# A change to a kernel

A Trainium2 kernel in raw Bass. Each change is traced through the code before it is run; then its result is given, and at the end why.

## The inputs

From the reference program:

~~~python
D_MODEL = 1024
BATCH = 1
SEQ = 1024
DEPTH = 1
HEAD_DIM = 64
ATTN_HEADS_PER_GROUP = 8
DILATED_GROUPS = ((128, 1), (512, 4), (2048, 16))
N_GROUPS = 3
ATTN_WIDTH = ATTN_HEADS_PER_GROUP * HEAD_DIM
N_ATTN_HEADS = N_GROUPS * ATTN_HEADS_PER_GROUP
QBLOCK = 128
N_BUCKETS = 32
MAX_DISTANCE = 2048
RWKV_HEADS = 8
RWKV_HEAD_SIZE = 64
RWKV_WIDTH = RWKV_HEADS * RWKV_HEAD_SIZE
DECAY_LORA = 64
AAA_LORA = 64
GN_EPS = 64e-5
RMS_EPS = 1e-6
QKV_COLS = 3 * N_GROUPS * ATTN_WIDTH
OFF_ATTN_GATE = QKV_COLS
OFF_RWKV = OFF_ATTN_GATE + ATTN_WIDTH
RWKV_SHIFT_COLS = 3 * RWKV_WIDTH + DECAY_LORA + AAA_LORA
OFF_RWKV_GATE = OFF_RWKV + RWKV_SHIFT_COLS
OFF_MERGE = OFF_RWKV_GATE + RWKV_WIDTH
IN_COLS = OFF_MERGE + 2 * D_MODEL
DEPTH_2 = 2
N_A_LAYERS = DEPTH_2 // 2
N_B_LAYERS = DEPTH_2 - N_A_LAYERS
CHUNK = 128
A_WIDTH = 2 * D_MODEL
A_GROUPS = 8
A_GROUP_CH = A_WIDTH // A_GROUPS
N_Q_HEADS = D_MODEL // HEAD_DIM
N_KV_HEADS = 4
Q_PER_KV = N_Q_HEADS // N_KV_HEADS
def setup_inputs(seed=0):
    out = dict(first_inputs(seed))
    for name, value in second_inputs(seed + 1).items():
        if name != "x":
            out[name + "_2"] = value
    return out
def setup_inputs(seed=0):
    import zlib
    import numpy as np
    out = dict(_drawn_inputs(seed))
    spreads = {}
    factors = {'rwkv_ln_b': 5.25, 'a_ln_g_2': 2.926, 'a_ln_b_2': 6.997}
    for name, (base, spread) in spreads.items():
        noise = np.random.default_rng([zlib.crc32(name.encode()), seed]).standard_normal(out[name].shape)
        drawn = base * np.exp(spread * noise) if base else spread * noise
        out[name] = __import__('jax').numpy.asarray(drawn.astype(out[name].dtype))
    for name, factor in factors.items():
        out[name] = (out[name] * factor).astype(out[name].dtype)
    return out
~~~

## The kernel

This version passes the check below. Parts that the changes do not touch are left out, as marked.

~~~python
from contextlib import ExitStack
import math
import numpy as np
import concourse.bass as bass
from concourse import mybir
F32 = mybir.dt.float32
F32R = mybir.dt.float32r
ALU = mybir.AluOpType
ACT = mybir.ActivationFunctionType
P = 128
T = 1024
D = 1024
HALF = 512
KT = D // P
PAIRS = 4
GROUPS = 3
DILATION = (1, 4, 16)
ATTN = 512
C = 64
NCH = T // C
# ... lines 21 to 30 left out
def shape_constants():
# ... lines 32 to 34 left out
    ident = np.eye(P)
    blocks = (r[:, None] // C == r[None, :] // C)
    ones = np.ones((P, P))
    centre = ident - blocks / C
# ... lines 39 to 50 left out
    packed = np.concatenate([np.asarray(x, np.float32) for x in (ident, blocks, ones, centre, strict, incl, *levels, ident2, causal, far, *pick)], axis=1)
    return packed
def bias_tiles(rel_bias):
    q, c = np.arange(P)[:, None], np.arange(2 * P)[None, :]
    rel = P + q - c
    tiles = np.empty((PAIRS, GROUPS, P, 2, 2 * P), rel_bias.dtype)
    for g, dil in enumerate(DILATION):
# ... lines 58 to 64 left out
        for p in range(PAIRS):
            for hh in range(2):
                tiles[p, g, :, hh, :] = np.where(ok, rel_bias[:, 8 * g + 2 * p + hh][bucket], rel_bias.dtype.type(-FAR))
    return tiles.reshape(PAIRS * GROUPS, P, 2, 2 * P)
# ... lines 69 to 79 left out
def build(nc, d, out):
    ctx = ExitStack()
    with ctx:
        base = (nc.sbuf_base + 255) // 256 * 256
        def at(name, kb, shape, dt=F32):
            n = int(np.prod(shape[1:])) * 4
            assert kb * KB + n <= 207 * KB + 512, (name, kb, n)
            return nc.alloc_sbuf_tensor_at(name, list(shape), dt, offset=base + int(kb * KB))
# ... lines 88 to 90 left out
        S2 = nc.alloc_psum_tensor("scores", [P, 2 * HALF], F32)
        PT2 = nc.alloc_psum_tensor("probs_t", [P, 2 * HALF], F32)
        PV = nc.alloc_psum_tensor("weighted", [P, HALF], F32)
        MB = nc.alloc_psum_tensor("max_rows", [P, HALF], F32)
        setup_bank = (S2[:, 0:HALF], S2[:, HALF:], PT2[:, 0:HALF], PT2[:, HALF:])
# ... lines 96 to 100 left out
        ident = cst[:, 0:128]
# ... lines 102 to 110 left out
        stat = at("stats", 24 + 6.5, [P, 384])
# ... lines 112 to 118 left out
        less_mix = stat[:, 16:29]
# ... lines 120 to 128 left out
        bias_t = at("bias_tile", 160, [P, 2, 2, 256])
        negl = at("neg_logits", 164, [P, 4, 256])
        prob = at("prob", 168, [P, 4, 256])
        ptsb = at("prob_t_sb", 172, [P, 4, 256])
# ... lines 133 to 139 stand in the diff
        rw_den = at("rows_den", 194, [34, GROUPS, HALF])
        rw_one = at("rows_best", 200, [34, HALF])
        weight = [at("weight_rows", 96, [P, GROUPS, HALF], F32R)] * (PAIRS - 1) + [at("weight_rows_last", 146, [P, GROUPS, HALF], F32R)]
        mixed_r = [at(f"mixed_{i}", kb, [P, T]) for i, kb in enumerate((128, 136, 132, 140))]
        negm = stat[:, 64:80]
        upw = at("lora_up", 205.5, [P, 512])
# ... lines 146 to 148 left out
        AM = at("a_mats", 128, [P, 2, NCH, 3, C])
# ... lines 150 to 152 left out
        reset = at("chunk_reset", 201, [P, T])
# ... lines 154 to 166 left out
        e_end = stat[:, 96:112]
# ... lines 168 to 204 left out
        den2 = stat[:, 352:368].rearrange("p (b x) -> p b x", b=2)
# ... lines 206 to 214 left out
        row_sq, row_var = stat[:, 128:144], stat[:, 144:152]
        oA_d = nc.dram_tensor("attn_out_scratch", (PAIRS, P, T), F32).ap()
# ... lines 217 to 223 left out
        for p in range(PAIRS):
# ... lines 225 to 234 left out
        for p in range(PAIRS):
            U_SIDE.append(len(units))
            last = p == PAIRS - 1
# ... lines 238 to 315 left out
        SIDE = [side_plan(p) for p in range(PAIRS)]
        quads = [(p, g, t) for p in range(PAIRS) for g in range(GROUPS) for t in range(4)]
        slot_of = {20 * p + 6 * g + 7 + t: c for c, (p, g, t) in enumerate(quads)}
        quad = [(i, i // 2, i % 2) for i in range(4)]
        pairwise = (quad[0], quad[2], quad[1], quad[3])
        v_slot = {20 * p + 6 * g + 7: 3 * p + g for p in range(PAIRS) for g in range(GROUPS)}
        A_SLOTS = 20 * PAIRS
# ... lines 323 to 326 left out
        A_END = 20 * PAIRS + 8
        LAST = PAIRS - 1
        stat_slots = {20 * p + 23 + j: [(p, j)] for p in range(LAST) for j in range(4)}
        stat_slots.update({20 * LAST + 23: [(LAST, 0), (LAST, 1)], 20 * LAST + 24: [(LAST, 2), (LAST, 3)]})
        best_slots = {20 * p + (27 if p < LAST else 25): p for p in range(PAIRS)}
        den_slots = {20 * p + (28 if p < LAST else 26): p for p in range(PAIRS)}
        weight_slots = {20 * p + (29 if p < LAST else 26): p for p in range(PAIRS)}
# ... lines 334 to 339 stand in the diff
        def runs(first):
            if first[0] == first[1]:
                return [(slice(0, 4), first[0])]
            return [(slice(i, 4, 2), b0) for i, b0 in enumerate(first)]
# ... lines 344 to 359 left out
        def E(name):
            if name not in made:
                made[name] = sem(name)
            return made[name]
# ... lines 364 to 375 left out
        def _(sp):
# ... lines 377 to 380 left out
            for u in range(2, U_END):
                name, src, nk = units[u]
                sp.wait_ge(E("w_split"), u - 1)
                dst = raw[:, u % 2, 0:nk, :]
                if u >= U_BO:
                    dst = raw[:, u % 2].rearrange("p k c -> p (k c)").rearrange("p (k n) -> p k n", k=2)
                sp.dma_start(dst, src).then_inc(w_raw[u % 2], 16)
                if u < U_R and u % 10 in (2, 5, 8):
                    gi = 3 * (u // 10) + u % 10 // 3
                    if gi >= 2:
                        sp.wait_ge(E("ttr_done"), 4 * (gi - 1))
# ... lines 392 to 397 left out
        def _(pool):
# ... lines 399 to 401 left out
            for u in range(U_END):
# ... lines 403 to 431 left out
                for p in range(PAIRS - 1):
# ... lines 433 to 439 left out
        def _(pe):
# ... lines 441 to 463 left out
            def h_tiles(hf):
                pe.wait_ge(E("x_scaled"), 4 * hf + 4)
                for f in range(8 * hf, 8 * hf + 8):
                    if f - 3 > 0:
                        pe.wait_ge(E("h1_lo"), f - 3)
                    for i in range(4):
                        m = pe.transpose(setup_bank[f % 4][:, i * P:(i + 1) * P], xt[:, 4 * hf + i, f % 8 * P:(f % 8 + 1) * P], ident)
                    m.then_inc(E("x_tr"), 1)
            def v_rows(gi):
# ... lines 473 to 477 left out
                for t in range(2):
                    for i in range(4):
                        m = pe.transpose(PT2[:, (4 * t + i) * P:(4 * t + i + 1) * P], vT[:, (4 * t + i) * P:(4 * t + i + 1) * P], ident)
                    m.then_inc(E("v_tr"), 1)
            def scores(c):
                p, g, t = quads[c]
# ... lines 484 to 486 left out
                if c > 0:
                    pe.wait_ge(E("ttr_done"), c)
                for i, hh, ti in pairwise:
# ... lines 490 to 492 left out
                    m = pe.matmul(S2[:, i * 256 + b0 * P:i * 256 + 256], qT[rows, gi % 2, n * P:n * P + P],
                                  kT[rows, gi % 2, (n - 1 + b0) * P:(n + 1) * P], start=True, stop=True)
                m.then_inc(E("s_full"), 1)
            def transposes(c):
                p, g, t = quads[c]
# ... lines 498 to 501 left out
                for i, hh, ti in quad:
                    for b in key_blocks(g, 2 * t + ti):
                        m = pe.transpose(PT2[:, i * 256 + b * P:i * 256 + b * P + P], prob[:, i, b * P:b * P + P], ident)
                m.then_inc(E("pt_full"), 1)
            def weighted(c):
                p, g, t = quads[c]
# ... lines 508 to 510 left out
                for ti in range(2):
                    n = 2 * t + ti
                    bs = key_blocks(g, n)
                    for b in bs:
                        for hh in range(2):
                            rows = slice(64 * hh, 64 * hh + 64)
                            i = 2 * hh + ti
                            m = pe.matmul(PV[rows, ti * P:ti * P + P], vrows[:, (3 * p + g) % 2, n - 1 + b, rows], ptsb[:, i, b * P:b * P + P],
                                          start=b == bs[0], stop=b == 1)
                m.then_inc(E("pv_full"), 1)
            def stat_rows(p, j):
# ... lines 522 to 531 stand in the diff
                pe.wait_ge(E("w_low"), p + 1)
                if 6 * p + b > 0:
                    pe.wait_ge(E("blended"), 6 * p + b)
                pe.matmul(MB[:], pick[:, th * P:th * P + P], weight[p][:, g, :], start=True, stop=True).then_inc(E("w_spread"), 1)
# ... lines 536 to 561 left out
            def spread(dst, col, done):
                for n in range(8):
                    for hh, r in enumerate(rows2):
                        m = pe.matmul(dst[r, n * P:n * P + P], stat[:, col + 2 * n + hh:col + 2 * n + hh + 1].to_broadcast([P, C]), ident, start=True, stop=True)
                m.then_inc(E(done), 1)
            def head_sums(src, done):
                for n in range(8):
                    m = pe.matmul(PV[:, 2 * n:2 * n + 2], src[:, n * P:n * P + P], blocks[:, 0:P:C], start=True, stop=True)
                m.then_inc(E(done), 1)
# ... lines 571 to 576 stand in the diff
                    pe.wait_ge(E("y_sq"), p)
                if p > 0:
                    pe.wait_ge(E("y_normed"), p)
                for h in range(2):
                    ma = pe.matmul(PT2[:, halves[h]], upw[64:128, p * P:p * P + P], lora[64:128, halves[h]], start=True, stop=True)
                    mw = pe.matmul(S2[:, halves[h]], upw[0:64, p * P:p * P + P], lora[0:64, halves[h]], start=True, stop=True)
                ma.then_inc(E("a_full"), 1)
                mw.then_inc(E("lw_full"), 1)
                if p == 0:
                    for b in range(6):
                        spread_weight(LAST, b)
# ... lines 588 to 590 left out
                    pe.wait_ge(E("blended"), 6 * PAIRS)
# ... lines 592 to 594 left out
                head_sums(ksq, "knorm_full")
                side(p, "norm")
                pe.wait_ge(E("lw_tanh"), p + 1)
                pe.wait_ge(E("kinv"), p + 1)
                spread(S2, 112, "kinv_full")
# ... lines 600 to 607 left out
                def products(cq):
                    for i in range(8):
                        for hh, r in enumerate(rows2):
                            c = 8 * cq + i
                            m = pe.matmul((S2, PT2)[hh][:, i * P:i * P + P], BK[r, c, :, :], AM[r, hh, c, 0:3:2, :], start=True, stop=True)
# ... lines 613 to 615 left out
                for f in range(4):
                    if 4 * p + f - 1 > 0:
                        pe.wait_ge(E("bk_rows"), 4 * p + f - 1)
                    for i in range(4):
                        m = pe.transpose((PV, MB)[f % 2][:, i * P:i * P + P], BK[:, 4 * f + i, :, :], ident)
# ... lines 621 to 627 left out
                for f in range(5):
# ... lines 629 to 633 left out
                    for w in range(4 * f, min(4 * f + 4, 17)):
                        m = pe.transpose((PV, MB)[f % 2][:, (w % 4) * P:(w % 4) * P + P], vpad[:, C * w:C * w + P], ident)
# ... lines 636 to 645 left out
                for lv in range(1, 6):
                    pe.wait_ge(E("a_level"), 6 * p + lv + 1)
                    for hf in range(2):
                        pe.wait_ge(E("inv_sb"), 12 * p + 2 * lv - 1 + hf)
                        for c in chunk_half[hf]:
                            for r in rows2:
                                m = pe.matmul(S2[r, c * C:c * C + C], AmT[r, lv % 2, c, :], Tm[r, c, :], start=True, stop=True)
                        m.then_inc(E("invx_full"), 1)
                        side(p, f"inv{4 * lv - 2 + hf}")
                    for hf in range(2):
# ... lines 656 to 660 left out
                        for c in chunk_half[hf]:
                            for r in rows2:
                                m = pe.matmul(S2[r, c * C:c * C + C], Xs[r, c, :], TT[r, c, :], start=True, stop=True)
# ... lines 664 to 668 left out
                for c in range(NCH):
                    n = NCH * p + c
                    pe.wait_ge(E("state"), n + 1)
                    for hh, r in enumerate(rows2):
                        m = pe.matmul(PV[r, 0:C], AM[:, hh, c, 0, :], SV[:, hh, 0, c, :], start=True, stop=True)
# ... lines 674 to 676 left out
                    for hh, r in enumerate(rows2):
                        m = pe.matmul(MB[r, 0:C], TT[r, c, :], xs[r, :], start=True, stop=True)
# ... lines 679 to 686 left out
                    for hh, r in enumerate(rows2):
                        o = S2[r, c * C:c * C + C]
                        pe.matmul(o, SV[:, hh, 0, c, :], AM[:, hh, c, 2, :], start=True, stop=False)
                        m = pe.matmul(o, SV[:, hh, 1, c, :], AM[:, hh, c, 1, :], start=False, stop=True)
# ... lines 691 to 693 left out
                if p < PAIRS - 1:
# ... lines 695 to 699 left out
                if p < PAIRS - 1:
# ... lines 701 to 703 left out
                if p < PAIRS - 1:
                    side(p + 1, "pre2")
                pe.wait_ge(E("y_rstd"), p + 1)
                spread(S2, 128, "y_rstd_full")
                if p < PAIRS - 1:
# ... lines 709 to 715 left out
            def sum_tile(buf, start, stop_):
                for i in range(8):
                    m = pe.matmul(PV[:, i:i + 1], buf[:, i * P:i * P + P], ones[:, 0:1], start=start and i == 0, stop=stop_ and i == 7)
# ... lines 719 to 816 left out
            def scores2(c):
# ... lines 818 to 820 left out
                pe.wait_ge(E("ttr_done"), len(quads) + c)
# ... lines 822 to 828 left out
            def transposes2(c):
                t = c % 4
                pe.wait_ge(E("pn_done"), c + 1)
                pe.wait_ge(E("pt_done"), len(quads) + c)
# ... lines 833 to 836 left out
            def weighted2(c):
                i, t = c // 4, c % 4
                pe.wait_ge(E("pt_done"), len(quads) + c + 1)
                pe.wait_ge(E("pv_free"), len(quads) + c)
# ... lines 841 to 870 left out
            acc = (MB[:], S2[:, 0:HALF], S2[:, HALF:], PT2[:, 0:HALF], PT2[:, HALF:], PV[:], G[0][:], G[1][:])
# ... lines 872 to 882 left out
            def bank_free(n):
                if n == 0:
                    pe.wait_ge(E("x3_sb"), 17)
                elif n < 3:
                    pe.wait_ge(E("ttr_done"), len(quads) + 4 * QP)
                elif n < 5:
                    pe.wait_ge(E("pt_done"), len(quads) + 4 * QP)
                elif n == 5:
                    pe.wait_ge(E("pv_free"), len(quads) + 4 * QP)
# ... lines 892 to 913 left out
        def _(dve):
            V = Own(dve, E("dve_chain"))
            v = nc.vector
            def mean_squares(hf):
                for i in (4 * hf + 1, 4 * hf + 3):
                    dve.wait_ge(E(f"load_{i}"), 16)
                    V(v.tensor_tensor_reduce(out=sq1[:], in0=xt[:, i, :], in1=xt[:, i, :], scale=1.0, scalar=0.0, op0=ALU.mult, op1=ALU.add,
                                             accum_out=stat[:, i:i + 1]))
                dve.wait_ge(E("squares"), 2 * hf + 2)
                V(v.tensor_scalar(stat[:, 8 + 4 * hf:12 + 4 * hf], stat[:, 4 * hf:4 * hf + 4], 1.0 / D, EPS, ALU.mult, ALU.add), E("mean_sq0"))
            def scale_rows(hf):
                cols = stat[:, 8 + 4 * hf:12 + 4 * hf]
                dve.wait_ge(E("sqrt0"), hf + 1)
                V(v.reciprocal(cols, cols))
                for i in range(4):
                    V(v.tensor_scalar(xt[:, 4 * hf + i, :], xt[:, 4 * hf + i, :], cols[:, i:i + 1], None, ALU.mult), E("x_scaled"))
            def h_low(hf):
                dst = slice(HALF * hf, HALF * hf + HALF)
                for k in range(8):
                    dve.wait_ge(E("h1_hi"), 8 * hf + k + 1)
                    dve.wait_ge(E("prm_in"), 32)
                    V(v.scalar_tensor_tensor(h1lo[:, k, dst], setup_bank[k % 4], gain["pre_norm_gain"][:, k:k + 1],
                                             h1hi[:, k, dst].bitcast(F32), ALU.mult, ALU.subtract), E("h1_lo"))
# ... lines 937 to 946 left out
            def biased(c):
                p, g, t = quads[c]
# ... lines 949 to 955 left out
                for i, hh, ti in quad:
# ... lines 957 to 959 left out
                    V(v.tensor_tensor_reduce(out=negl[:, i, lo:256], in0=S2[:, i * 256 + lo:i * 256 + 256], in1=bias_t[:, gi % 2, hh, lo:256],
                                             scale=-1.0, scalar=3e38, op0=ALU.add, op1=ALU.min, accum_out=st_max[:, n, col:col + 1]),
                      E("ttr_done") if i == 3 else None)
            def collect(c):
                p, g, t = quads[c]
                dve.wait_ge(E("pv_full"), c + 1)
                if c % 12 == 0 and p >= 2:
                    dve.wait_ge(E("oa_out"), 16 * (p - 1))
                V(v.tensor_copy(natural(numer[p % 2][:, g:g + 1, :], g, t), permuted(PV[:, 0:256].unsqueeze(1), g)), E("pv_free"))
            def best_of(p):
                dve.wait_ge(E("stat_in"), 4 * p + 4)
# ... lines 971 to 973 left out
            def den_of(p):
# ... lines 975 to 978 left out
                V(v.reciprocal(rw_one[:], rw_one[:]))
            def weight_of(p):
                V(v.tensor_tensor(rw_max[:], rw_max[:], rw_one[:].unsqueeze(1).to_broadcast([34, GROUPS, HALF]), ALU.mult), E("w_rows"))
            def weight_low(p):
                dve.wait_ge(E("w_high"), p + 1)
                V(v.tensor_tensor(weight[p][64:98], rw_max[:], weight[p][0:34].bitcast(F32), ALU.subtract), E("w_low"))
            def blend(p, b):
                th, g = b // 3, b % 3
                hs = slice(HALF * th, HALF * th + HALF)
                num = numer[p % 2]
                dve.wait_ge(E("w_spread"), 6 * p + b + 1)
                V(v.tensor_tensor(num[:, g, hs], num[:, g, hs], MB[:], ALU.mult), E("blended"))
# ... lines 991 to 994 left out
            def mixed_in(i):
                dst = (lora[:], *raw_of)[i]
                for h in range(2):
                    dve.wait_ge(g_evac[h], outs_before[U_R + i] + 1)
                V(v.tensor_tensor(dst[:, 1:T], dst[:, 1:T], mixed_r[i][:, 0:T - 1], ALU.add), E("mixed"))
            V(v.memset(st_max[:], 0.0))
            V(v.memset(st_den[:], 0.0))
            V(v.memset(weight[0][:].bitcast(F32), 0.0))
            V(v.memset(rw_max[:], 1.0))
            V(v.memset(rw_den[:], 1.0))
            for s in range(A_END):
                if s in v_slot:
                    v_rows(v_slot[s])
                if s in slot_of:
                    biased(slot_of[s])
# ... lines 1010 to 1021 stand in the diff
                if s in blend_slots:
                    blend(*blend_slots[s])
                if s > A_SLOTS and (s - A_SLOTS) % 2 == 0:
# ... lines 1025 to 1036 left out
                        dve.wait_ge(E("z_tanh"), 2 * p + h + 1)
                        V(v.scalar_tensor_tensor(z, z, 1.0, G[h][:], ALU.add, ALU.mult), emptied(u, h))
            lo_, hi_ = slice(0, 64), slice(64, 128)
            rows2 = (lo_, hi_)
# ... lines 1041 to 1068 stand in the diff
                V(v.tensor_tensor(kka[:], kk[:], aT[:], ALU.mult))
                dve.wait_ge(E("bonus_full"), p + 1)
                if p == 0:
                    dve.wait_ge(E("oa_out"), 16 * PAIRS)
                V(v.tensor_tensor(bon[:], PT2[:], vpad[:, C:C + T], ALU.mult), E("bonus_done"))
                dve.wait_ge(E("exps"), p + 1)
                V(v.tensor_copy(e_end, ec[:, C - 1:T:C]))
                def chunks(ap):
                    return ap.rearrange("p (c t) -> p c t", t=C)
                for hh, r in enumerate(rows2):
                    V(v.tensor_tensor(AM[r, hh, :, 2, :], chunks(rT[r, :]), chunks(ec[r, :]), ALU.mult))
# ... lines 1080 to 1085 stand in the diff
                    cs = slice(8 * cq, 8 * cq + 8)
                    dve.wait_ge(E("amat_full"), 2 * p + cq + 1)
                    for hh in range(2):
                        bank = (S2, PT2)[hh][:].rearrange("p (c x t) -> p c x t", c=8, x=2)
                        b, k = rows2[hh], krows[hh]
                        masked(Aab[b, cs, :], bank[b, :, 0, :], mask_a[b, 0:C])
                        masked(AM[b, hh, cs, 1, :], bank[b, :, 1, :], mask_a[b, C:2 * C])
                        masked(AM[k, hh, cs, 0, :], bank[k, :, 0, :], mask_a[k, 0:C])
                        masked(AM[k, hh, cs, 2, :], bank[k, :, 1, :], mask_a[k, C:2 * C], E("amat_done") if hh else None)
                for f in range(4):
                    bank = (PV, MB)[f % 2][:].rearrange("p (w x c) -> p w x c", w=4, x=2)
                    dve.wait_ge(E("vr_tr"), 5 * p + f + 1)
                    for kind in range(2):
                        V(v.tensor_copy(SV[hi_, 0, kind, 4 * f:4 * f + 4, :], bank[hi_, :, 0, :]), E("vr_even") if kind else None)
# ... lines 1100 to 1107 left out
                bank = [slice(HALF * hf, HALF * hf + HALF) for hf in range(2)]
                def rows(ap, hf):
                    return ap[:, ch[hf]].rearrange("p c t -> p (c t)")
                for hf in range(2):
                    dve.wait_ge(E("inv_first"), 2 * p + hf + 1)
                    V(v.tensor_tensor(Tm[:, ch[hf]], PT2[:, bank[hf]].rearrange("p (c t) -> p c t", t=C), ident2.unsqueeze(1).to_broadcast([P, 8, C]), ALU.add), E("inv_sb"))
                for lv in range(1, 6):
                    for hf in range(2):
                        dve.wait_ge(E("invx_full"), 10 * p + 2 * lv - 1 + hf)
                        V(v.tensor_copy(rows(Xs, hf), S2[:, bank[hf]]), E("invx_sb"))
                    if lv < 5:
                        level_of(lv + 1)
                    for hf in range(2):
                        dve.wait_ge(E("inv_full"), 10 * p + 2 * lv - 1 + hf)
                        if lv < 5:
                            V(v.tensor_tensor(rows(Tm, hf), rows(Tm, hf), PT2[:, bank[hf]], ALU.add))
                        V(v.tensor_tensor(rows(TT, hf), rows(TT, hf), S2[:, bank[hf]], ALU.add), E("inv_sb"))
                V(v.memset(SV[lo_, 0, 0, 0, :], 0.0))
                V(v.memset(SV[hi_, 1, 0, 0, :], 0.0), E("state"))
                for c in range(NCH):
                    n = NCH * p + c
                    dve.wait_ge(E("sx_full"), n + 1)
                    V(v.tensor_copy(xs[:], PV[:, 0:C]), E("sx_sb"))
# ... lines 1131 to 1133 left out
                    V(v.tensor_copy(SV[lo_, 0, 1, c, :], MB[lo_, 0:C]), E("su_even"))
# ... lines 1135 to 1145 left out
                if p == PAIRS - 1:
# ... lines 1147 to 1151 left out
                V(v.tensor_scalar(stat[:, 128:144], PV[:, 0:16], 1.0 / C, GN_EPS, ALU.mult, ALU.add), E("y_var"))
                V(v.tensor_tensor(yc[:], yc[:], z, ALU.mult))
                dve.wait_ge(E("y_sd"), p + 1)
                V(v.reciprocal(stat[:, 128:144], stat[:, 128:144]), E("y_rstd"))
                V(v.scalar_tensor_tensor(bon[:], bon[:], chan["rwkv_ln_b"][:, one], z, ALU.add, ALU.mult))
                if p == PAIRS - 1:
# ... lines 1158 to 1160 left out
                V(v.tensor_tensor(yc[:], yc[:], S2[:], ALU.mult), E("y_normed"))
# ... lines 1162 to 1180 left out
            def rstd():
                norms[0] += 1
                col = stat[:, 344:352]
                dve.wait_ge(E("sq_used"), SUMS_BEFORE[norms[0]])
                V(v.tensor_scalar(col, PV[:, 0:8], 1.0 / D, EPS, ALU.mult, ALU.add), E("norm_var"))
                dve.wait_ge(E("norm_sd"), norms[0])
                V(v.reciprocal(col, col), E("rstd"))
# ... lines 1188 to 1207 left out
            bn = stat[:, 128:320].rearrange("p (n s x) -> p n s x", n=8, s=4)
            mv = stat[:, 320:336].rearrange("p (n x) -> p n x", n=8)
# ... lines 1210 to 1217 left out
            def v_rows_in(i):
# ... lines 1219 to 1225 left out
                if i == 0:
                    dve.wait_ge(E("ws_tr"), 1)
                    V(v.tensor_tensor(wsT[:], S2[:].rearrange("p (g t) -> p g t", g=8), causal.unsqueeze(1).to_broadcast([P, 8, P]), ALU.mult), E("ws_t"))
# ... lines 1229 to 1246 left out
            for i in range(16):
# ... lines 1248 to 1255 left out
                V(v.scalar_tensor_tensor(sg[:].rearrange("p (n t) -> p n t", n=8), S2[:].rearrange("p (n t) -> p n t", n=8), ln_g[:, i:i + 1],
# ... lines 1257 to 1285 left out
            def biased2(c):
                i, t = c // 4, c % 4
                dve.wait_ge(E("s_full"), len(quads) + c + 1)
                dve.wait_ge(E("exp_done"), len(quads) + c)
                for x, hh, ti in quad:
                    lo = P if 2 * t + ti == 0 else 0
                    col = c % 2 * 4 + x
                    V(v.tensor_tensor_reduce(out=neg2[:, x, lo:256], in0=S2[:, x * 256 + lo:x * 256 + 256], in1=alibi[:, i % 2, hh, lo:256],
                                             scale=-1.0, scalar=3e38, op0=ALU.add, op1=ALU.min, accum_out=negm[:, col:col + 1]))
                for hh in range(2):
                    cols = slice(c % 2 * 4 + 2 * hh, c % 2 * 4 + 2 * hh + 2)
                    V(v.tensor_scalar(negm[:, cols], negm[:, cols], neg_sink[:, 2 * i + hh:2 * i + hh + 1], None, ALU.min), E("ttr_done") if hh else None)
            def normalised2(c):
                t = c % 4
                dve.wait_ge(E("exp_done"), len(quads) + c + 1)
                den, es = den2[:, c % 2, 0:4], den2[:, c % 2, 4:8]
                V(v.tensor_tensor(den, den, es, ALU.add))
                V(v.reciprocal(den, den))
# ... lines 1304 to 1308 left out
            def gated2(c):
                i, t = c // 4, c % 4
                dve.wait_ge(E("pv_full"), len(quads) + c + 1)
                cs = slice(256 * t, 256 * t + 256)
                V(v.tensor_copy(ys[:, i, cs], PV[:, 0:256]), E("pv_free"))
            def gate2(i):
                V(v.scalar_tensor_tensor(ys[:, i, :], ys[:, i, :], 0.5, zs2[:, i % 2, :], ALU.mult, ALU.mult), E("gated"))
            for s in range(S_SLOTS + 1):
# ... lines 1317 to 1336 left out
                for is_z, i, u, h in ends_in.get(s, ()):
                    if is_z:
                        scaled(u, h, scaled_s)
                    else:
                        cs = slice(HALF * h, HALF * h + HALF)
                        wait_full(dve, u, h)
                        dve.wait_ge(E("s_full"), len(quads) + 4 * (i - 1))
                        V(v.scalar_tensor_tensor(q2[:, i % 2, cs], G[h][:], 0.125, nrs[:, cs], ALU.mult, ALU.mult), emptied(u, h))
            acc = (MB[:], S2[:, 0:HALF], S2[:, HALF:], PT2[:, 0:HALF], PT2[:, HALF:], PV[:], G[0][:], G[1][:])
# ... lines 1346 to 1350 left out
            for n in range(8):
# ... lines 1352 to 1356 left out
                V(v.reciprocal(var, var))
# ... lines 1358 to 1360 left out
        def _(act):
            A = Own(act, E("act_chain"))
            a = nc.scalar
            act.dma_start(ident, d["shape_consts"][:, 0:128]).then_inc(E("ident_in"), 16)
            act.dma_start(prm[:, 0:129], d["channel_vectors"]).then_inc(E("prm_in"), 16)
            act.dma_start(sink, d["b_sinks_2"].to_broadcast([P, 16])).then_inc(E("prm_in"), 16)
            def load_table(func):
                A(a.activation(stat[:, 383:384], ident[:, 0:1], func))
            act.wait_ge(E("ident_in"), 16)
            load_table(ACT.Sqrt)
            def row_squares(hf):
                for i in (4 * hf, 4 * hf + 2):
                    act.wait_ge(E(f"load_{i}"), 16)
                    A(a.activation(sq0[:], xt[:, i, :], ACT.Square, accum_out=stat[:, i:i + 1]), E("squares"))
            def row_roots(hf):
                cols = stat[:, 8 + 4 * hf:12 + 4 * hf]
# ... lines 1377 to 1385 left out
            A(a.activation(less_k_a, half_k_a, ACT.Copy, bias=1.0, scale=-1.0))
            A(a.activation(less_mix, mix, ACT.Copy, bias=1.0, scale=-1.0))
            A(a.mul(half_ln_w, chan["rwkv_ln_w"], 0.5), None)
            def h_high(hf):
                for k in range(8):
                    act.wait_ge(E("x_tr"), 8 * hf + k + 1)
                    A(a.activation(h1hi[:, k, HALF * hf:HALF * hf + HALF], setup_bank[k % 4], ACT.Copy, scale=gain["pre_norm_gain"][:, k:k + 1]), E("h1_hi"))
            h_high(0)
            row_squares(1)
            row_roots(1)
# ... lines 1396 to 1401 stand in the diff
                if c > 0:
                    act.wait_ge(E("pv_full"), c)
                todo = runs([key_blocks(g, 2 * t + ti)[0] for ti in range(2)])
                src = PT2[:].rearrange("p (n k) -> p n k", n=4)
                for j, (sl, b0) in enumerate(todo):
                    A(a.activation(ptsb[:, sl, b0 * P:256], src[:, sl, b0 * P:256], ACT.Copy), E("pt_done") if j == len(todo) - 1 else None)
            def exps(c):
                p, g, t = quads[c]
                act.wait_ge(E("ttr_done"), c + 1)
                if c > 0:
                    act.wait_ge(E("pt_full"), c)
                for i, hh, ti in quad:
                    n = 2 * t + ti
                    lo = key_blocks(g, n)[0] * P
                    col = 32 * g + hh
                    A(a.activation(prob[:, i, lo:256], negl[:, i, lo:256], ACT.Exp, bias=st_max[:, n, col:col + 1], scale=-1.0, accum_out=st_den[:, n, col:col + 1]),
                      E("exp_done") if i == 3 else None)
# ... lines 1419 to 1427 stand in the diff
                    A(a.activation(dst[rows, 2, :].rearrange("p (l r) -> p r l", r=16)[:, 8 * hn:8 * hn + 8, :], src2[:, th], ACT.Copy), E("stat_in") if th else None)
            def weight_exp(p):
                act.wait_ge(E("row_diff"), p + 1)
                A(a.activation(rw_max[:], rw_max[:], ACT.Exp), E("row_exp"))
            def weight_high(p):
                act.wait_ge(E("w_rows"), p + 1)
                if 0 < p < LAST:
                    act.wait_ge(E("w_spread"), 6 * p)
                A(a.activation(weight[p][0:34], rw_max[:], ACT.Copy), E("w_high"))
            def raw_half(u, h, dst, mixed_sb, col):
                cs = slice(HALF * h, HALF * h + HALF)
                wait_full(act, u, h)
                A(a.activation(dst[:, cs], G[h][:], ACT.Copy, scale=less_mix[:, col:col + 1]))
                A(a.activation(mixed_sb[:, cs], G[h][:], ACT.Copy, scale=mix[:, col:col + 1]), emptied(u, h))
            def first_half(i):
                act.wait_ge(E("s_full"), 44 if i < 4 else 48)
                raw_half(U_R + i // 2, i % 2, (lora[:], *raw_of)[i // 2], mixed_r[i // 2][:], (12, 0, 4, 8)[i // 2])
            def attn_out(p):
                act.wait_ge(E("fin_done"), 2 * p + 2)
                act.dma_start(oA_d[p], numer[p % 2][:, 0, :]).then_inc(E("oa_out"), 16)
            act.wait_ge(E("c_in"), 32)
            A(a.activation(pick[:], pick_raw[:], ACT.Copy))
            for s in range(A_END):
                if s in oa_slots:
                    attn_out(oa_slots[s])
                if s - 1 in slot_of:
                    copy_back(slot_of[s - 1])
# ... lines 1455 to 1458 left out
                if s in best_slots:
                    weight_exp(best_slots[s])
                if s in weight_slots:
                    weight_high(weight_slots[s])
                if s < A_SLOTS:
# ... lines 1464 to 1471 left out
                    elif r % 3 < 2:
# ... lines 1473 to 1476 left out
                        dst = (qT, kT)[r % 3]
                        A(a.activation(perm_half(dst[:, gi % 2, :], g, h), nat_half(G[b][:], g), ACT.Copy, scale=(0.125, 1.0)[r % 3]), emptied(v, b))
                else:
                    first_half(s - A_SLOTS)
# ... lines 1481 to 1488 stand in the diff
                for e in range(i0 // 8, i1 // 8):
                    j, h = GATES_BEFORE[p] + e // 2, e % 2
                    i = j - GATES_BEFORE[p + 1]
                    u = U_SIDE[p] + e // 2
# ... lines 1493 to 1513 left out
            act.wait_ge(E("w_low"), PAIRS)
            half_rate = -0.5 * math.exp(-0.5)
            for p in range(PAIRS):
# ... lines 1517 to 1526 left out
                A(a.activation(logw[:], S2[:], ACT.Tanh, bias=half_w0[:, one], scale=0.5), E("lw_tanh"))
                A(a.activation(logw[:], logw[:], ACT.Copy, bias=half_rate, scale=half_rate), E("logw"))
                A(a.activation(aT[:], aT[:], ACT.Copy, bias=0.5, scale=0.5), E("a_sig"))
                side_out(p, "in")
                if p == 0:
                    attn_out(LAST)
                act.wait_ge(E("knorm_sb"), p + 1)
                A(a.activation(stat[:, 112:128], stat[:, 112:128], ACT.Sqrt), E("k_sqrt"))
# ... lines 1535 to 1541 left out
                for f in range(4):
                    act.wait_ge(E("bk_tr"), 4 * p + f + 1)
                    A(a.activation(BKt[:, 4 * f:4 * f + 4, :], (PV, MB)[f % 2][:].rearrange("p (n c) -> p n c", n=4), ACT.Copy), E("bk_rows"))
# ... lines 1545 to 1548 left out
                for f in range(5):
                    bank = (PV, MB)[f % 2][:].rearrange("p (w x c) -> p w x c", w=4, x=2)
# ... lines 1551 to 1553 left out
                    for kind in range(2):
                        A(a.activation(SV[lo_, 1, kind, w0 + s0 - 1:w1 - 1, :], bank[lo_, s0:w1 - w0, 1, :], ACT.Copy), E("vr_odd") if kind else None)
# ... lines 1556 to 1559 left out
                if p == PAIRS - 1:
                    act.wait_ge(E("inv_sb"), 12 * PAIRS)
                    for k in range(4):
                        act.dma_start(oA[k][:], oA_d[k]).then_inc(E("oa_in"), 16)
                for c in range(NCH):
                    side_out(p, f"scan{3 * c}")
                    act.wait_ge(E("su_full"), NCH * p + c + 1)
                    A(a.activation(SV[hi_, 1, 1, c, :], MB[hi_, 0:C], ACT.Copy), E("su_odd"))
# ... lines 1568 to 1570 left out
                A(a.activation(yT[:], S2[:], ACT.Copy), E("y_sb"))
                if p == PAIRS - 1:
                    act.wait_ge(E("oa_in"), 64)
                    for k in range(3):
                        A(a.activation(ohi[:, k, :], oA[k][:], ACT.Copy), E("high_part"))
# ... lines 1576 to 1579 left out
                A(a.activation(stat[:, 128:144], stat[:, 128:144], ACT.Sqrt), E("y_sd"))
                if p < PAIRS - 1:
# ... lines 1582 to 1586 left out
            for k in range(3, 8):
# ... lines 1588 to 1591 left out
                A(a.activation(ohi[:, k, :], oF[:, k, :] if k >= 4 else oA[k][:], ACT.Copy), E("high_part"))
            for j in range(KT):
                act.wait_ge(E("merged"), j + 1)
                A(a.activation(mhi[:, j, :], gates[:, 2 * j + 1, :], ACT.Copy, scale=0.5), E("high_part"))
# ... lines 1596 to 1609 left out
            def root():
                sq_n[1] += 1
                act.wait_ge(E("norm_var"), sq_n[1])
                A(a.activation(stat[:, 344:352], stat[:, 344:352], ACT.Sqrt), E("norm_sd"))
                act.wait_ge(E("rstd_full"), sq_n[1])
                A(a.activation(nrs[:], S2[:], ACT.Copy), E("nrs"))
            def product_tile(u, dst, j):
                for h in range(2):
                    wait_full(act, u, h)
                    A(a.activation(dst[:, j, HALF * h:HALF * h + HALF], G[h][:], ACT.Copy), emptied(u, h))
                square(dst, j)
# ... lines 1621 to 1624 left out
            for k in range(KT):
                act.wait_ge(E("x2"), k + 1)
                act.dma_start(x2_d[:, k, :], y1[:, k, :]).then_inc(E("x2_out"), 16)
                A(a.activation(h2hi[:, k, :], y1[:, k, :], ACT.Copy, scale=g2[:, k:k + 1]), E("high_part"))
# ... lines 1629 to 1687 left out
            def copy_back2(c):
                act.wait_ge(E("pt_full"), len(quads) + c + 1)
                act.wait_ge(E("pv_full"), len(quads) + c)
# ... lines 1691 to 1694 left out
            def exps2(c):
                i, t = c // 4, c % 4
                act.wait_ge(E("ttr_done"), len(quads) + c + 1)
                act.wait_ge(E("pt_full"), len(quads) + c - 1)
# ... lines 1699 to 1771 left out
~~~

## The check

Each version is built for the chip and then run in the instruction-level simulator with its race detector on. The run must end, and the outputs must be finite and agree with the reference within bounds. A version can fail by a data race, a semaphore race, a deadlock, NaN or inf, wrong values, a read of memory that it has not written, or a refusal by the build. The simulator fills memory that was never written with NaN and refuses most reads of bytes that still belong to an earlier tile.

## Change 1, to the kernel above

~~~diff
--- before.py
+++ after.py
@@ -133,7 +133,7 @@
         numer = [at("numer0", 176, [P, GROUPS, T]), at("numer1", 108, [P, GROUPS, T])]
         zs = [at("z_silu0", 156, [P, T]), at("z_silu1", 120, [P, T])]
         st_max = at("row_max", 124, [P, 8, 66])
-        st_den = at("row_den", 204, [P, 8, 66])
+        st_den = at("row_den", 202, [P, 8, 66])
         pick_raw = at("pick_raw", 102, [P, 2 * P])
         pick = at("pick", 126.25, [P, 2 * P], F32R)
         rw_max = at("rows_max", 188, [34, GROUPS, HALF])
@@ -334,6 +334,8 @@
         low_slots = {20 * p + (30 if p < LAST else 27): p for p in range(PAIRS)}
         blend_slots = {20 * p + 31 + b: (p, b) for p in range(LAST) for b in range(6)}
         oa_slots = {20 * p + 38: p for p in range(LAST)}
+        def stat_bank(p, j):
+            return (MB[:], S2[:, 0:HALF], S2[:, HALF:], MB[:])[j] if p == LAST else MB[:]
         def key_blocks(g, n):
             first = n == 0 if g == 0 else (n % 2 == 0 if g == 1 else True)
             return (1,) if first else (0, 1)
@@ -522,10 +524,14 @@
                 pe.wait_ge(E("exp_done"), 12 * p + 12)
                 if p > 0:
                     pe.wait_ge(E("blended"), 6 * p)
-                if 4 * p + j > 0:
+                if p < LAST and 4 * p + j > 0:
                     pe.wait_ge(E("stat_in"), 4 * p + j)
+                if p == LAST and j in (0, 3):
+                    pe.wait_ge(E("stat_in"), 4 * p if j == 0 else 4 * p + 1)
+                if p == LAST and j in (1, 2):
+                    pe.wait_ge(E("ttr_done"), len(quads))
                 for i in range(4):
-                    m = pe.transpose(MB[0:66, i * P:i * P + P], (st_max, st_den)[j // 2][:, 4 * (j % 2) + i, :], ident)
+                    m = pe.transpose(stat_bank(p, j)[0:66, i * P:i * P + P], (st_max, st_den)[j // 2][:, 4 * (j % 2) + i, :], ident)
                 m.then_inc(E("stat_tr"), 1)
             def spread_weight(p, b):
                 th, g = b // 3, b % 3
@@ -571,6 +577,8 @@
             for p in range(PAIRS):
                 pe.wait_ge(E("lora_tanh"), 1)
                 pe.wait_ge(E("up_in"), 32)
+                if p == 0:
+                    pe.wait_ge(E("stat_in"), 4 * PAIRS)
                 if p > 0:
                     pe.wait_ge(E("y_centred"), p)
                 if p > 0:
@@ -1010,12 +1018,12 @@
                 if s - 2 in slot_of:
                     collect(slot_of[s - 2])
                 if s in best_slots:
+                    if best_slots[s] == LAST:
+                        V(v.memset(weight[LAST][:].bitcast(F32), 0.0))
                     best_of(best_slots[s])
                 if s in den_slots:
                     den_of(den_slots[s])
                 if s in weight_slots:
-                    if weight_slots[s] == LAST:
-                        V(v.memset(weight[LAST][:].bitcast(F32), 0.0))
                     weight_of(weight_slots[s])
                 if s in low_slots:
                     weight_low(low_slots[s])
@@ -1041,28 +1049,40 @@
             krows = (hi_, lo_)
             V(v.memset(vpad[:, 0:C], 0.0))
             V(v.memset(vpad[:, C + T:], 0.0))
+            V(v.memset(reset[:], 1.0))
+            V(v.memset(reset[:, 0:T:C], 0.0))
             mixed_in(3)
             for b in range(6):
                 blend(LAST, b)
-            for hh in range(2):
-                V(v.memset(AM[krows[hh], hh, :, 1, :], 0.0))
             def low_of_o(k):
                 dve.wait_ge(E("high_part"), PART["o"] + k + 1)
                 V(v.tensor_tensor(olo[:, k, :], oF[:, k, :] if k >= 4 else oA[k][:], ohi[:, k, :].bitcast(F32), ALU.subtract), E("low_part"))
             for p in range(PAIRS):
                 one = slice(p, p + 1)
-                V(v.memset(reset[:], 1.0))
-                V(v.memset(reset[:, 0:T:C], 0.0))
+                if p > 0:
+                    V(v.memset(reset[:], 1.0))
+                    V(v.memset(reset[:, 0:T:C], 0.0))
+                def key_norm():
+                    dve.wait_ge(E("knorm_full"), p + 1)
+                    V(v.tensor_scalar(stat[:, 112:128], PV[:, 0:16], 1e-24, None, ALU.max), E("knorm_sb"))
+                def key_scale():
+                    dve.wait_ge(E("k_sqrt"), p + 1)
+                    V(v.reciprocal(stat[:, 112:128], stat[:, 112:128]), E("kinv"))
                 dve.wait_ge(E("k_gain"), p + 1)
+                if p == 0:
+                    dve.wait_ge(E("oa_out"), 16 * LAST)
                 V(v.tensor_tensor(kmod[:], kgain[:], rkT[:], ALU.mult))
+                if p == 0:
+                    key_norm()
                 V(v.scalar_tensor_tensor(rkr[:], rT[:], chan["rwkv_r_k"][:, one], kmod[:], ALU.mult, ALU.mult), E("rkr"))
+                if p == 0:
+                    key_scale()
                 dve.wait_ge(E("logw"), p + 1)
                 V(v.tensor_tensor_scan(out=cum[:], data0=reset[:], data1=logw[:], initial=0.0, op0=ALU.mult, op1=ALU.add))
                 V(v.tensor_tensor(logw[:], cum[:], logw[:], ALU.subtract), E("cum"))
-                dve.wait_ge(E("knorm_full"), p + 1)
-                V(v.tensor_scalar(stat[:, 112:128], PV[:, 0:16], 1e-24, None, ALU.max), E("knorm_sb"))
-                dve.wait_ge(E("k_sqrt"), p + 1)
-                V(v.reciprocal(stat[:, 112:128], stat[:, 112:128]), E("kinv"))
+                if p > 0:
+                    key_norm()
+                    key_scale()
                 dve.wait_ge(E("kinv_full"), p + 1)
                 V(v.scalar_tensor_tensor(kk[:], rkT[:], chan["rwkv_k_k"][:, one], S2[:], ALU.mult, ALU.mult))
                 dve.wait_ge(E("a_sig"), p + 1)
@@ -1080,6 +1100,9 @@
                     V(v.scalar_tensor_tensor(AM[r, hh, :, 0, :], chunks(kk[r, :]), -1.0, chunks(logw[r, :]), ALU.mult, ALU.mult))
                     V(v.tensor_tensor(BK[r, :, hh, :], chunks(kka[r, :]), chunks(cum[r, :]), ALU.mult))
                     V(v.tensor_tensor(BK[r, :, 1 - hh, :], chunks(kmod[r, :]), chunks(cum[r, :]), ALU.mult), E("ak_ready") if hh else None)
+                if p == 0:
+                    for hh in range(2):
+                        V(v.memset(AM[krows[hh], hh, :, 1, :], 0.0))
                 def masked(dst, src, m, signal=None):
                     V(v.tensor_tensor(dst, src, m.unsqueeze(1).to_broadcast([64, 8, C]), ALU.mult), signal)
                 for cq in range(2):
@@ -1396,6 +1419,8 @@
             h_high(1)
             act.dma_start(cst[:, 128:NCONST], d["shape_consts"][:, 128:NCONST]).then_inc(E("c_in"), 16)
             act.dma_start(pick_raw[:], d["shape_consts"][:, NCONST:NCONST + 2 * P]).then_inc(E("c_in"), 16)
+            act.dma_start(upw[0:64, :], d["rwkv_w_up"][0]).then_inc(E("up_in"), 16)
+            act.dma_start(upw[64:128, :], d["rwkv_a_up"][0]).then_inc(E("up_in"), 16)
             def copy_back(c):
                 p, g, t = quads[c]
                 act.wait_ge(E("pt_full"), c + 1)
@@ -1419,9 +1444,10 @@
             def stat_rows(p, j):
                 act.wait_ge(E("stat_tr"), 4 * p + j + 1)
                 hn, dst = j % 2, (rw_max, rw_den)[j // 2]
-                A(a.activation(dst[32 * hn:32 * hn + 2, 0, :], MB[0:2, :], ACT.Copy))
-                src1 = MB[32:34, :].rearrange("p (r x q) -> p x r q", r=2, x=2)
-                src2 = MB[64:66, :].rearrange("p (r x l) -> p x r l", r=8, x=2)
+                bank = stat_bank(p, j)
+                A(a.activation(dst[32 * hn:32 * hn + 2, 0, :], bank[0:2, :], ACT.Copy))
+                src1 = bank[32:34, :].rearrange("p (r x q) -> p x r q", r=2, x=2)
+                src2 = bank[64:66, :].rearrange("p (r x l) -> p x r l", r=8, x=2)
                 for th in range(2):
                     rows = slice(32 * th, 32 * th + 2)
                     A(a.activation(dst[rows, 1, :].rearrange("p (q r) -> p r q", r=4)[:, 2 * hn:2 * hn + 2, :], src1[:, th], ACT.Copy))
@@ -1481,8 +1507,6 @@
                 if s == A_SLOTS + 4:
                     act.wait_ge(E("mixed"), 1)
                     A(a.activation(lora[0:64, :], lora[0:64, :], ACT.Tanh), E("lora_tanh"))
-            act.dma_start(upw[0:64, :], d["rwkv_w_up"][0]).then_inc(E("up_in"), 16)
-            act.dma_start(upw[64:128, :], d["rwkv_a_up"][0]).then_inc(E("up_in"), 16)
             lo_, hi_ = slice(0, 64), slice(64, 128)
             def side_out(p, place):
                 i0, i1 = SIDE[p][place]
~~~

### Trace

1. Hunks in order.
 - `st_den` moves from KB 204 to KB 202.
 - `stat_bank` is new and sends the last pair's j=1 and j=2 to the two S2 halves.
 - PE `stat_rows` gets new waits on `stat_in` and `ttr_done`, and the new bank.
 - The PE pair loop waits `stat_in` 4*PAIRS at p=0.
 - DVE zeroes `weight[LAST]` at the best slot (85) instead of the weight slot (86).
 - After the slot loop DVE zeroes and sets `reset` earlier and drops the two AM memsets. In the pair loop, `reset` is rewritten only for p>0, `oa_out` 48 is waited before `kmod`, and `key_norm`/`key_scale` go earlier for p=0.
 - The AM memsets return after the `ak_ready` writes, for p=0.
 - The two `upw` DMAs move from after the ACT slot loop to before it.
 - ACT `stat_rows` reads `stat_bank`.

2. Space. `st_den` is 8*66*4 = 2112 bytes, so it spans KB 202 to 204.0625. `rw_one` is 512*4 = 2048 bytes, KB 200 to 202, and touches without overlap. `upw` is 2048 bytes, KB 205.5 to 207.5. `at` allows 207*KB+512 bytes and this allocation is unchanged. The old `st_den` reached 206.0625 and would have met an early `upw`; the new one does not. `rw_den` is KB 194 to 200. Other names at 202 or 205.5 may stand in left-out lines; nothing printed lies there during the attention slots except `reset`.

3. `reset` spans KB 201 to 205, over half of `rw_one` and all of `st_den`. Does its early memset hit a live reader? `rw_one` is last read by `weight_of(3)` at slot 86, on DVE itself through `V`. `st_den` is last written by ACT `exps(47)` and last read by the PE transposes of j=2 and j=3. `best_of(3)` waits `stat_in` 16, which ACT raises only after `stat_tr` 16. The memset follows on DVE, so those reads are over.

4. Can something overwrite `reset` between the memset and the p=0 scan? The DVE work between the memset and the pair loop is `mixed_in(3)` on `mixed_r[3]` and a raw tile, then six blends on `numer[1]` (KB 108 to 120). The ACT work for the pair also runs beside the same memset in pairs 1 to 3, where `reset` is set at the head of the pair. No printed write lands on KB 201 to 205.

5. `stat_rows` for the last pair. `stat_slots` gives slot 83: j=0,1 and slot 84: j=2,3.
 - j=0 goes to MB: waits `exp_done` 48, `blended` 18, `stat_in` 12. Blends of pair 2 run in slots 71 to 76, so MB is free.
 - j=1 goes to S2 columns 0 to 511: waits `ttr_done` 48, raised by the last `biased` read of S2. The last `scores` is c=47 at slot 82.
 - j=2 goes to S2 columns 512 to 1023: same wait.
 - j=3 goes back to MB: waits `stat_in` 13, which means ACT has finished with j=0.
 Each S2 half is 512 fp32, one 2 KiB bank. The Trainium skill's PSUM page makes a same bank and quadrant access by two engines a hardware error. Here ACT reads MB while PE fills S2, and the two halves are different banks, so no pair meets.

6. Are the increments exact? Each PE call raises `stat_tr` once and each ACT call raises `stat_in` once, at th=1. ACT waits `stat_tr` 4p+j+1: 13, 14, 15, 16. PE no longer waits `stat_in` between j=0, 1 and 2, and the matmul order on PE keeps `stat_tr` in order. `bank[0:2]`, `[32:34]` and `[64:66]` start on quadrants, and the views have the same shapes as on MB.

7. Who next writes S2? `mw` in the pair loop at p=0. The added wait for `stat_in` 16 comes before it, so ACT's reads of both halves have ended. ACT reaches 16 before anything that depends on `lw_full`, so the wait cannot form a cycle.

8. `weight[LAST]` is KB 146 to 152. At slot 85 the memset precedes `best_of`, so the old cover of `stat_in` 16 is gone. What remains? `collect(47)` at slot 84 waits `pv_full` 48, so all PE reads by scores, transposes and weighting are complete. `mixed_r` ends at KB 144, so ACT's `first_half` does not touch it. The first data writer is `weight_high(3)`, after `w_rows`, which DVE signals after the memset. Apart from AM (step 9), any other occupant of these bytes stands in left-out lines.

9. AM is 2*16*3*64*4 = 24576 bytes, KB 128 to 152, over `mixed_r` and `weight[LAST]`. The moved memsets write `AM[krows[hh], hh, :, 1, :]`. The products read `0:3:2`, never index 1. `masked` writes index 1 only on `b = rows2[hh]`, the other half. The first full-height read of index 1 is the output matmul in the scan, after `state`, a later DVE signal. DVE writes no other value there, so zero holds for all pairs. `weight[LAST]` readers ended before `blend(LAST, 5)`.

10. `key_norm` earlier at p=0: can it deadlock? DVE waits `knorm_full`, then signals `knorm_sb`, issues `rkr`, then waits `k_sqrt`. ACT reaches its `knorm_sb` wait after `lw_tanh`, `logw`, `a_sig`, `side_out(0,"in")` and `attn_out(LAST)`. The last waits `fin_done` 8; `blend` for the last pair is earlier on DVE. PE `head_sums(ksq, ...)` follows `blended` 24, also earlier. A PE wait on `rkr` before `head_sums` would be a cycle, but `rkr` feeds the bonus, which DVE awaits only after `kka`; its lines are left out. `logw` is signalled before `k_sqrt` on ACT, so the swapped wait order is safe.

11. The wait `oa_out` 48. DMAs on this semaphore: `attn_out(0..2)` at slots 38, 58, 78, and `attn_out(3)` in ACT's pair 0. Can the fourth help meet 48? Its gate `fin_done` 8 precedes the DVE wait, so DVE does not hold it back. The DMA page says completion is not FIFO per issuing engine, so partial increments could in principle mix on the chip.

12. What bears on this? The wait replaces an order lost when `upw` moved: previously `upw` followed `attn_out(2)` on ACT's queue and `up_in` 32 reached DVE through `a_full`. A checker that accepted that chain as covering the `numer[0]` read treats same-queue DMAs as completing in order, and then 48 means the first three. Whether `kmod` lies on `numer[0]` is left out, as are lines 1517 to 1526. So the concern stays a residual risk, not a proven fault. In time, three DMAs issued from slot 78 back are long finished by pair 0.

13. `upw` early: two DMAs, `up_in` 32 total, PE waits 32; the bytes KB 205.5 to 207.5 have no printed writer before.

14. Weighing: banks, counters, zero rows and ordering all close on printed lines. The riskiest new access is ACT's read of S2 against `mw`, closed by `pe.wait_ge(E("stat_in"), 4 * PAIRS)`. The ranking of possible faults puts a semaphore race on `oa_out` first, then a race with an unseen buffer at KB 146 or 202. The forecast is a pass with that reserve.

Verdict before the run: it passes the check (chance of passing: 69 in 100).

### Result

The version failed with a semaphore race.

~~~text
SemaphoreRace: Activation (I-26335) increments semaphore 222:oa_out from 48 to 64 and is not ordered after DVE (I-20855)'s wait for it >= 48, which can be met by Activation (I-26148) (incremented it to 48) and also by this update: on hardware the wait may pass after either.
~~~

## Trying a fix

Step 11 found it: I-20855 is the new `oa_out` 48 wait before `kmod`, and I-26335 is `attn_out(LAST)`, raising 48 to 64. Ordering that increment after the three counted ones cures it. Waiting on Activation before its pair loop also covers pair 0's writes there.

~~~diff
--- before.py
+++ after.py
@@ -1537,4 +1537,5 @@
                         act.dma_start(gates_d[:, j, HALF * h:HALF * h + HALF], buf).then_inc(E("gate_out"), 16)
             act.wait_ge(E("w_low"), PAIRS)
+            act.wait_ge(E("oa_out"), 16 * LAST)
             half_rate = -0.5 * math.exp(-0.5)
             for p in range(PAIRS):
~~~

`attn_out(LAST)` now issues only after `attn_out(0)` to `attn_out(2)` have completed, so the 64 cannot help meet DVE's 48. Those three are issued in the slot loop, before the new wait, and need only earlier blends, so no cycle forms. No count or space changes. The reserve is a race at KB 146, 202 or 205.5 with a left-out buffer, which the first message could have hidden. Chance of passing: 77 in 100.

The patched version passed the check.

The run confirms that the wait for 48 before the fourth store ends the reported race; the patched version was not run on a chip. It adds more order than the reported race needs: standing before the pair loop, it also holds ACT's earlier pair 0 work; directly before `attn_out(LAST)` it would already order the two increments. "also covers pair 0's writes there" rests on left-out lines, so whether those writes need the earlier place is not shown. "need only earlier blends" guesses at left-out lines, where `fin_done` is raised. Change 1's hunks were not tested singly.

## Why change 1 failed

An increment that could meet a wait in place of one it counted must be ordered after the wait or after the increments it counted. The message shows the first condition; the second is a rule of the check, and the patch meets it. Before the change no printed line waited for 48: likely the `upw` DMAs, behind the third store, protected `kmod`. On a chip (not run) harm also needs a write behind the wait, `kmod` or a later one, to overlie bytes of an earlier store still unread.

The trace in hindsight. Step 12 went wrong. Step 11 had the pair: "Its gate `fin_done` 8 precedes the DVE wait, so DVE does not hold it back". Step 12 then let it go as "a residual risk, not a proven fault". Its reason was that a checker which accepted the old `upw` chain would read 48 as the first three. That does not follow: within one ring a later packet's write comes after an earlier packet's read, which can protect `numer[0]`, but it does not order completion increments. "Long finished" in time is no order either.

The printed waits pointed to the new one: `collect` waits for `16 * (p - 1)`, at most 32, and `16 * PAIRS` is the full total. For `collect` at p=2 and p=3 the next store is gated by `fin_done` of a pair whose blends DVE issues after the wait. For 48 those blends come before it, and no printed wait made ACT await the three earlier stores.

Step 14's claim that "banks, counters, zero rows and ordering all close on printed lines" is false: the order of the wait for 48 and the fourth store had not closed.

To carry over. When a change adds or moves a wait for an intermediate value of a semaphore, list every increment that the wait does not count and require each that could meet it in place of a counted one to be ordered after that wait or after the increments it counts; elapsed time and a shared DMA queue give no such order.
